# A change to a kernel

A Trainium2 kernel in raw Bass. Each change is traced through the code before it is run; then its result is given, and at the end why.

## The inputs

From the reference program:

~~~python
D_MODEL = 1024
BATCH = 1
SEQ = 256
DEPTH = 1
N_HEADS_DIL = 6
N_HEADS_MOBA = 6
N_HEADS_MEM = 4
N_HEADS_MIX = N_HEADS_DIL + N_HEADS_MOBA + N_HEADS_MEM
HEAD_DIM = D_MODEL // N_HEADS_MIX
W_DIL = N_HEADS_DIL * HEAD_DIM
W_MOBA = N_HEADS_MOBA * HEAD_DIM
W_MEM = N_HEADS_MEM * HEAD_DIM
MIX_WIDTH = W_DIL + W_MOBA + W_MEM
IN_WIDTH = 3 * W_DIL + 3 * W_MOBA + W_MEM
DIL_CONFIGS = ((128, 1), (512, 4), (2048, 16))
BAND_BLOCK = 128
MOBA_BLOCK = 256
MOBA_TOPK = 3
MOBA_QBLOCK = 128
MEM_LEN = 256
PEER_HEADS = 8
PEER_NKEYS = 128
PEER_EXPERTS = PEER_NKEYS * PEER_NKEYS
PEER_TOPK = 16
PEER_DKEY = 256
PEER_CHUNK = 128
RMS_EPS = 1e-6
NEG_INF = -1e30
DEPTH_2 = 2
RW_HEADS = 8
RW_HEAD = 64
RW_DIM = RW_HEADS * RW_HEAD
RW_LORA_W = 64
RW_LORA_A = 64
RW_LORA_G = 128
RW_SPLITS = [RW_DIM, 2 * RW_DIM, 3 * RW_DIM, 3 * RW_DIM + RW_LORA_W,
             3 * RW_DIM + RW_LORA_W + RW_LORA_A]
SG_GROUPS = 4
SG_CHUNK = 128
SG_GROUP_DIM = 128
AB_MIX_DIM = RW_DIM + SG_DIM
def setup_inputs(seed=0):
    out = dict(first_inputs(seed))
    for name, value in second_inputs(seed + 1).items():
        if name != "x":
            out[name + "_2"] = value
    return out
def setup_inputs(seed=0):
    import zlib
    import numpy as np
    out = dict(_drawn_inputs(seed))
    spreads = {}
    factors = {'qg_dil': 3.283,
     'kg_dil': 3.652,
     'qg_moba': 3.013,
     'kg_moba': 2.864,
     'qg_mem': 2.923,
     'kg_mem': 2.816,
     'og_dil': 2.992,
     'og_moba': 2.738,
     'og_mem': 3.03,
     'rw_w2_2': 5.317,
     'rw_a0_2': 3.235,
     'rw_k_k_2': 4.996,
     'rw_k_a_2': 4.716,
     'rw_gn_g_2': 8.0,
     'rw_gn_b_2': 8.0,
     'sg_ln_g_2': 8.0,
     'sg_ln_b_2': 8.0,
     'mla_q_norm_2': 8.0,
     'mla_kv_norm_2': 8.0,
     'moe_b_group_2': 4.831,
     'moe_b_expert_2': 8.0}
    for name, (base, spread) in spreads.items():
        noise = np.random.default_rng([zlib.crc32(name.encode()), seed]).standard_normal(out[name].shape)
        drawn = base * np.exp(spread * noise) if base else spread * noise
        out[name] = jnp.asarray(drawn.astype(out[name].dtype))
    for name, factor in factors.items():
        out[name] = (out[name] * factor).astype(out[name].dtype)
    return out
~~~

## The kernel

This version passes the check below. Parts that the changes do not touch are left out, as marked.

~~~python
from collections import deque
from contextlib import ExitStack, contextmanager
import math
import numpy as np
import concourse.bass as bass
from concourse import mybir
ALU = mybir.AluOpType
ACT = mybir.ActivationFunctionType
F32 = mybir.dt.float32
F32R = mybir.dt.float32r
U32 = mybir.dt.uint32
AX = mybir.AxisListType.X
P = 128
S = 256
NT = S // P
D = 1024
DC = D // P
# ... lines 18 to 24 left out
PH, PK, TOPK = 8, 128, 16
ROWS = PH * TOPK
# ... lines 27 to 29 left out
GROUP_SLOTS = TOPK
# ... lines 31 to 38 left out
NG, NPG = 4, 8
NE = NG * NPG
FF = 512
PAIRS = 2 * S
# ... lines 43 to 63 left out
    c["iota"] = np.tile(np.arange(PAIRS + P, dtype=np.float32), (P, 1))
# ... lines 65 to 70 left out
    group = np.arange(DC) // 3
# ... lines 72 to 74 left out
    rows, units = np.arange(2 * P // 16)[:, None, None], np.arange(16)[None, :, None]
# ... lines 76 to 97 left out
    at, parts, n = {}, [], 0
    for k, v in c.items():
        v = np.ascontiguousarray(v, dtype=np.float32)
        at[k] = (n, v.shape[1])
# ... lines 102 to 114 left out
    at, n = {}, 0
    for name, _, _, cols in vector_columns():
        at[name] = (n, cols)
# ... lines 118 to 120 left out
    def __init__(self, nc, name):
        self.sem = nc.alloc_semaphore(name=name)
        self.count = self.start = 0
    def up(self, n=1):
        self.count += n
        return self.sem
    def at(self, n):
        return self.start + n
# ... lines 129 to 131 left out
    def __init__(self, k, slots):
        self.k, self.slots = k, slots
        self.sources = []
        self.issued = self.free = 0
        self.rings = []
        self.next = deque((n, None) for n in range(slots))
        self.at, self.turn, self.places = {}, {}, {}
        self.used = [0] * MOST_SLOTS
        self.landed = [Signal(k.nc, f"weights_landed_{slots}_{i}") for i in range(MOST_SLOTS)]
    def add(self, aps):
        first = len(self.sources)
# ... lines 143 to 159 left out
    def view(self, n, kc, cols):
        return self.slot(n)[:, 0:kc * cols].rearrange("p (k n) -> p k n", k=kc)
    def load(self, sp):
        n = self.issued
        i, _ = self.next.popleft()
        self.next.append((i, n))
        self.at[n], self.places[n] = i, self.memory(i)
# ... lines 167 to 174 left out
    def wait_landed(self, pe, n):
        pe.wait_ge(self.landed[self.at[n]].sem, 16 * self.turn[n])
# ... lines 177 to 181 left out
    def prefetch(self, sp, end, first, freed, held=0, most=MOST_SLOTS, used=None):
        used = used or self.k.products
        self.free = end
        for _ in range(most * (end - first + 1)):
# ... lines 186 to 193 left out
    def refill(self, sp, most=MOST_SLOTS):
        for _ in range(most):
# ... lines 196 to 198 left out
class Kernel:
    def __init__(self, nc, dram, ctx):
        self.nc, self.dram, self.ctx, self.allocated = nc, dram, ctx, 0
# ... lines 202 to 205 left out
        self.products = signal("products")
        self.dve_evacuated = signal("dve_evacuated")
        self.act_evacuated = signal("act_evacuated")
        self.dve_step = signal("dve_step")
        self.act_step = signal("act_step")
        self.small_loaded = signal("small_loaded")
        self.x_landed = signal("x_landed")
        self.mem_landed = signal("mem_landed")
        self.masks_landed = signal("masks_landed")
# ... lines 215 to 227 left out
        self.places_ready = signal("places_ready")
        self.scores_ready = signal("scores_ready")
        self.scores_read = signal("scores_read")
        self.shift_ready = signal("shift_ready")
# ... lines 232 to 235 left out
        self.exps_ready = signal("exps_ready")
# ... lines 237 to 255 left out
        self.rows_indexed = signal("rows_indexed")
# ... lines 257 to 301 left out
        self.ps = ctx.enter_context(nc.psum_tensor("banks", [P, 8, 512], F32))
        self.streams = [WeightStream(self, n) for n in (FIRST_SLOTS, SLOTS)]
        self.stream = self.streams[0]
        self.const_at, _ = shape_constants()
# ... lines 306 to 310 left out
        self.slots_T = self.sb("slots_T", [P, 3, S])
# ... lines 312 to 314 left out
        self.stream.rings = [self.sb("weight_ring", [P, self.stream.slots, SLOT], ctx=self.ring_place)]
    def sb(self, name, shape, dt=F32, ctx=None):
        self.allocated += 1
        return (ctx or self.ctx).enter_context(self.nc.sbuf_tensor(f"{name}_{self.allocated}", shape, dt))
# ... lines 319 to 324 left out
    def const(self, name, rows=P):
        a, n = self.const_at[name]
        return self.dram["consts"][0:rows, a:a + n]
    def col(self, name, i, rows=P):
        a, _ = self.col_at[name]
        return self.cols_sb[0:rows, a + i:a + i + 1]
    def cols(self, name, rows=P):
        a, n = self.col_at[name]
        return self.cols_sb[0:rows, a:a + n]
    def v(self, ins):
        ins.then_inc(self.dve_step.up(), 1)
        self.nc.vector.wait_ge(self.dve_step.sem, self.dve_step.count)
# ... lines 337 to 353 left out
def run_products(k, units, tiles=(0, 0), beside=None, loads=(), most=MOST_SLOTS):
# ... lines 355 to 357 left out
    for tile, _, who, copies in units:
# ... lines 359 to 408 left out
def mm(k, out, lhsT, rhs, start=True, stop=True):
    return k.nc.tensor.matmul(out, lhsT, rhs, start=start, stop=stop)
def copy_out(k, out, rows, cols, scale=None, cols0=0, rows0=0):
# ... lines 412 to 421 left out
def token_products(k, xT, kc, tile, cols, c0, width, out, who=None, copy=None):
    units = []
    for tt in range(NT):
        def prod(ps, kk, tt=tt):
# ... lines 426 to 429 left out
        units.append((tile, [lambda ps, kk=kk, prod=prod: prod(ps, kk) for kk in range(kc)],
                      who or "va"[tt % 2], [cp]))
# ... lines 432 to 436 left out
class HighLow:
    PIECES = 4
    def __init__(self, k, tiles, x, c):
        self.k, self.tiles, self.x = k, tiles, x
        self.x_high, self.x_low = (k.sb(f"inputs_{n}", [P, DC, S], F32R, ctx=c)[:, :, :] for n in ("high", "low"))
        self.parts = [k.sb(f"weights_{n}", [P, self.PIECES, 2, 512], F32R, ctx=c) for n in ("high", "low")]
# ... lines 443 to 482 left out
def split_features(k, first, tiles, x, out, scale=None, loads=()):
# ... lines 484 to 539 left out
def norm_and_turn(k, x, gb, loads, products=None, hT=None, out=None, logits=None, eps=1e-5):
    nc = k.nc
    with ExitStack() as c:
# ... lines 543 to 546 left out
        if products:
            xT, first = products
            parts = HighLow(k, [first, first + 1], xT, c)
            done = {(0, 0): 4, (1, 0): 4, (0, 1): 5, (1, 1): 6}
        with k.stage() as block:
# ... lines 552 to 621 left out
            def _(dve):
                v = nc.vector
                def summed(tt, j):
                    if products:
                        dve.wait_ge(k.products.sem, k.products.at(done[tt, j]))
                        k.v(v.scalar_tensor_tensor(out=half_of(tt, j), in0=half_of(tt, j), scalar=ALPHA,
                                                   in1=k.ps[:, 2 * tt + j, :], op0=ALU.mult, op1=ALU.add))
                    v.bn_stats(st[:, tt, j, :], half_of(tt, j) if products else k.ps[:, 2 * tt + j, :]
                               ).then_inc(k.half_summed.up(), 1)
# ... lines 631 to 688 left out
def attention(k, heads, pairs_out, beside=lambda pool, h: None):
# ... lines 690 to 696 left out
    SCORES, DIAGS = LAG + 2, LAG
    with ExitStack() as c:
        sc = k.sb("scores", [P, SCORES, 2 * S], ctx=c)
# ... lines 700 to 705 left out
        with k.stage() as block:
# ... lines 707 to 710 left out
            def _(pe):
                def scores(i):
                    if i >= BANKS:
                        pe.wait_ge(k.exps_ready.sem, k.exps_ready.at(NT * (i - BANKS + 2)))
                    for tt in range(NT):
                        for n in range(len(heads[i][0])):
                            for h in (i, i + 1):
                                q, kt = heads[h][0][n], heads[h][1][n]
                                last = mm(k, score(h, tt), q[:, tt * P:(tt + 1) * P], kt[:, 0:width(h, tt)],
                                          n == 0, n == len(heads[i][0]) - 1)
                                if tt == NT - 1 and n == len(heads[i][0]) - 1:
                                    last.then_inc(k.scores_ready.up(), 1)
# ... lines 723 to 755 left out
            def _(dve):
                v = nc.vector
                def shifted(h):
# ... lines 759 to 826 left out
def first_projections(k, x, tiles, q_T, k_T, vs, masks, biases, groups):
    nc, sb = k.nc, k.sb
    UNITS, VALUES, BANKS, HEADS = 16, 6, 6, 16
    is_q = lambda u: u < 3 or 6 <= u < 9 or u in (12, 13)
    pair = lambda u: (u if u < 3 else u - 3 if u < 9 else u - 6 if u < 14 else u - 8)
# ... lines 832 to 854 left out
    products = {("unit", u): u + 1 for u in range(UNITS)}
# ... lines 856 to 859 left out
    with ExitStack() as c:
# ... lines 861 to 866 left out
        squares = sb("head_squares", [P, 3, S], ctx=c)
# ... lines 868 to 882 left out
        with k.stage() as block:
# ... lines 884 to 897 left out
            def _(pe):
# ... lines 899 to 912 left out
                def unit(u):
                    for turned, first in (("x_turn", 0), ("mem_turn", 14)):
                        if u == first:
                            pe.wait_ge(k.dve_evacuated.sem, k.dve_evacuated.at(served[turned, 3]))
                    src_high, src_low = xT if u < 14 else memT
                    ps = placed_at(("unit", u))
                    pe.wait_ge(k.weights_high.sem, k.weights_high.at(u + 1))
                    for ch in range(DC):
                        mm(k, ps[:, 0:S], part(w_high, u)[:, ch, :], src_high[:, ch, :], ch == 0, False)
                        mm(k, ps[:, 0:S], part(w_high, u)[:, ch, :], src_low[:, ch, :], False, False)
                    pe.wait_ge(k.weights_low.sem, k.weights_low.at(u + 1))
                    for ch in range(DC):
                        last = mm(k, ps[:, 0:S], part(w_low, u)[:, ch, :], src_high[:, ch, :], False, ch == DC - 1)
                    last.then_inc(k.products.up(), 1)
# ... lines 927 to 943 left out
                def summed(u):
                    pe.wait_ge(k.squares_ready.sem, k.squares_ready.at(u + 1))
                    mm(k, k.ps[0:HEADS, BANKS + u // 8, 0:S], sums_of[:, u % 8, :], squares[:, u % 3, :], u % 8 == 0,
                       u % 8 == 7).then_inc(k.sums_ready.up(), 1)
# ... lines 948 to 975 left out
            def _(dve):
# ... lines 977 to 986 left out
                    dve.wait_ge(k.act_evacuated.sem, k.act_evacuated.at(served[("unit", u)]))
# ... lines 988 to 1009 left out
                def weight_low(n):
                    dve.wait_ge(k.weights_high.sem, k.weights_high.at(n + 1))
                    v.tensor_tensor(part(w_low, n), raw(n), part(w_high, n), ALU.subtract).then_inc(k.weights_low.up(), 1)
                dve.wait_ge(k.small_loaded.sem, k.small_loaded.at(16 * 4))
# ... lines 1014 to 1051 left out
            def _(act):
# ... lines 1053 to 1062 left out
                def unit(u):
                    act.wait_ge(k.products.sem, k.products.at(products[("unit", u)]))
                    nc.scalar.activation(dst(u), bank(("unit", u))[:, 0:S], ACT.Copy).then_inc(k.act_evacuated.up(), 1)
                def values(n):
                    _, _, width, c0 = value[n // 2]
                    act.wait_ge(k.products.sem, k.products.at(products[("value", n)]))
                    nc.scalar.activation(vs[:, n % 2, c0:c0 + width], bank(("value", n))[:, 0:width],
                                         ACT.Copy).then_inc(k.act_evacuated.up(), 1)
                def turned_high(item):
                    dve_turns = item[1] + 1 + (4 if item[0] == "mem_turn" else 0)
                    act.wait_ge(k.rows_turned.sem, k.rows_turned.at(dve_turns))
                    for j in range(2):
                        src, gain_, high, _ = turned_of(item, j)
                        nc.scalar.activation(high, src, ACT.Copy, scale=gain_).then_inc(k.inputs_high.up(), 1)
                def weight_high(n):
# ... lines 1078 to 1083 left out
                    nc.scalar.activation(part(w_high, n), raw(n), ACT.Copy).then_inc(k.weights_high.up(), 1)
# ... lines 1085 to 1096 left out
                act.wait_ge(k.shift_ready.sem, k.shift_ready.at(1))
# ... lines 1098 to 1105 left out
                act.wait_ge(k.shift_ready.sem, k.shift_ready.at(2))
# ... lines 1107 to 1110 left out
                act.wait_ge(k.shift_ready.sem, k.shift_ready.at(3))
# ... lines 1112 to 1122 left out
                act.wait_ge(k.shift_ready.sem, k.shift_ready.at(4))
# ... lines 1124 to 1127 left out
                values(3)
                weight_high(27)
# ... lines 1130 to 1136 stand in the diff
        q_T = sb("queries_T", [P, H_MIX // 2, S], ctx=c)
        k_T = sb("keys_T", [P, H_MIX // 2, S], ctx=c)
        masks = sb("attention_constants", [P, 3, P + S], ctx=c)
        biases = sb("dilated_biases", [P, H_DIL, P + S], ctx=c)
        groups = sb("mixed_groups", [P, 3 * (DC + P)], ctx=c)
        group_norm = sb("mixed_group_norms", [3, S], ctx=c)
        first_projections(k, x, tiles, q_T, k_T, vs, masks, biases, groups)
        mixed = sb("mixed_T", [P, DC, S], ctx=c)
        squares = sb("mixed_squares_T", [P, DC, S], ctx=c)
# ... lines 1146 to 1155 left out
        def squared(pool, h):
            if h >= 7 and h % 2 or h == H_MIX - 1:
                for p in range((h - 7) // 2, H_MIX // 2 if h == H_MIX - 1 else (h - 5) // 2):
                    pool.wait_ge(k.heads_taken.sem, k.heads_taken.at(p + 1))
# ... lines 1160 to 1167 stand in the diff
        rows_of = groups[0:3, 3 * DC:].rearrange("p (g n) -> p g n", g=3)
# ... lines 1169 to 1178 stand in the diff
                def projected(tt, j):
                    if tt == 0:
                        k.stream.wait_landed(pe, first + j)
                    w = k.stream.view(first + j, DC, 512)
# ... lines 1183 to 1196 left out
                for ch in range(DC):
                    last = mm(k, k.ps[0:3, 4, 0:S], of_group[:, ch, :], squares[:, ch, :], ch == 0, ch == DC - 1)
                last.then_inc(k.sums_ready.up(), 1)
                pe.wait_ge(k.norms_ready.sem, k.norms_ready.at(1))
                for g in range(3):
                    mm(k, k.ps[:, 5 + g, 0:S], rows_of[:, g, :], group_norm[:, :]).then_inc(k.norms_spread.up(), 1)
                projected(0, 0)
# ... lines 1204 to 1209 stand in the diff
            def _(dve):
                v = nc.vector
                def summed(tt, j):
                    dve.wait_ge(k.products.sem, k.products.at(2 * tt + j + 1))
                    v.tensor_tensor(half_of(tt, j), half_of(tt, j), k.ps[:, 2 * tt + j, :],
                                    ALU.add).then_inc(k.half_summed.up(), 1)
                def scaled(tt):
                    dve.wait_ge(k.row_sums.sem, k.row_sums.at(2 * (tt + 1)))
                    k.v(v.tensor_tensor(f[:, tt, 0:1], f[:, tt, 0:1], f[:, tt, 1:2], ALU.add))
                    v.tensor_scalar(f[:, tt, 0:1], f[:, tt, 0:1], 1.0 / D, 1e-6, ALU.mult,
                                    ALU.add).then_inc(k.shift_ready.up(), 1)
# ... lines 1221 to 1223 left out
                def taken(tt, j):
                    dve.wait_ge(k.rows_turned.sem, k.rows_turned.at(2 * tt + j + 1))
                    gains = k.cols("g_ffn")[:, 4 * j:4 * j + 4].unsqueeze(2).to_broadcast([P, 4, P])
                    v.tensor_tensor(hT[:, 4 * j:4 * j + 4, tt * P:(tt + 1) * P],
                                    k.ps[:, 4 + 2 * tt + j, :].rearrange("p (c n) -> p c n", c=4), gains,
                                    ALU.mult).then_inc(k.dve_evacuated.up(), 1)
                dve.wait_ge(k.sums_ready.sem, k.sums_ready.at(1))
                v.tensor_scalar(group_norm[:, :], k.ps[0:3, 4, 0:S], 1e-6, None, ALU.add).then_inc(k.shift_ready.up(), 1)
                dve.wait_ge(k.norms_rooted.sem, k.norms_rooted.at(1))
                v.reciprocal(group_norm[:, :], group_norm[:, :]).then_inc(k.norms_ready.up(), 1)
                for ch in range(DC):
                    dve.wait_ge(k.norms_spread.sem, k.norms_spread.at(1 + ch // 3))
                    v.scalar_tensor_tensor(out=mixed[:, ch, :], in0=mixed[:, ch, :], scalar=k.col("og_dil", ch),
                                           in1=k.ps[:, 5 + ch // 3, 0:S], op0=ALU.mult,
                                           op1=ALU.mult).then_inc(k.norms_applied.up(), 1)
                summed(0, 0)
                summed(0, 1)
                scaled(0)
# ... lines 1242 to 1248 stand in the diff
            @block.scalar
            def _(act):
                act.wait_ge(k.shift_ready.sem, k.shift_ready.at(1))
                nc.scalar.activation(group_norm[:, :], group_norm[:, :], ACT.Sqrt).then_inc(k.norms_rooted.up(), 1)
                for tt in range(NT):
                    for j in range(2):
                        act.wait_ge(k.half_summed.sem, k.half_summed.at(2 * tt + j + 1))
                        if tt:
                            act.wait_ge(k.row_sums.sem, k.row_sums.at(2 * tt + j - 1))
                        nc.scalar.activation(square[:, j, :], half_of(tt, j), ACT.Square,
                                             accum_out=f[:, tt, j:j + 1]).then_inc(k.row_sums.up(), 1)
                    act.wait_ge(k.shift_ready.sem, k.shift_ready.at(tt + 2))
                    nc.scalar.activation(f[:, tt, 0:1], f[:, tt, 0:1], ACT.Sqrt).then_inc(k.norms_rooted.up(), 1)
def top16(k, lists, between):
    v = k.nc.vector
    steps = [lambda a, b, t, i: v.max(t[:, 0:8], a),
             lambda a, b, t, i: v.max_index(i[:, 0:8], t[:, 0:8], a),
             lambda a, b, t, i: v.match_replace(b, t[:, 0:8], a, -3e38),
             lambda a, b, t, i: v.max(t[:, 8:16], b),
             lambda a, b, t, i: v.max_index(i[:, 8:16], t[:, 8:16], b)]
    for n, step in enumerate(steps):
        for item in lists:
            step(*item).then_inc(k.dve_step.up(), 1)
# ... lines 1272 to 1277 stand in the diff
    def __init__(self, k, c, index, slots):
        self.k, self.index, self.slots = k, index, slots
        self.pick = k.sb("token_of_half", [P, HALF_P], ctx=c)
        self.h = k.sb("h_rows", [P, NT, D], ctx=c)
        self.rows = [k.sb(f"{n}_rows", [P, m, D], ctx=c) for n, m in zip("uv", BUFFERS_OF)]
        self.dots = k.sb("row_dots", [P, ROW_BUFFERS], ctx=c)
        self.squashed = k.sb("row_dots_squashed", [P, ROW_BUFFERS], ctx=c)
        self.gate = k.sb("row_gates", [P, ROW_BUFFERS, HALF_P], ctx=c)
    @staticmethod
    def place(j):
        group, n = divmod(j, GROUP_SLOTS)
        return group % NT, group // NT * GROUP_SLOTS + n
    def landed(self, eng, which, j):
        turn, b = divmod(j, BUFFERS_OF[which])
        eng.wait_ge(self.k.row_landed[which][b], 16 * (turn + 1))
    def gather(self, pool, which, j):
        k, b, (tt, slot) = self.k, j % BUFFERS_OF[which], self.place(j)
        pool.indirect_dma_start(self.rows[which][:, b, :], None, k.dram[("peer_u_rows", "peer_v_rows")[which]],
                                bass.IndirectOffsetOnAxis(ap=self.index[:, tt, slot:slot + 1], axis=0)
                                ).then_inc(k.row_landed[which][b], 16)
# ... lines 1298 to 1313 stand in the diff
    def dot(self, dve, j):
# ... lines 1315 to 1330 left out
        k, b, (tt, slot) = self.k, j % ROW_BUFFERS, self.place(j)
# ... lines 1332 to 1337 left out
    def add(self, pe, j):
        k, b, (tt, slot) = self.k, j % ROW_BUFFERS, self.place(j)
        self.landed(pe, 1, j)
        pe.wait_ge(k.row_gates_ready.sem, k.row_gates_ready.at(j + 1))
        top, low = slice(0, HALF_P), slice(HALF_P, P)
        for tokens, half, places in ((top, 0, top), (low, 0, low), (top, 1, low), (low, 1, top)):
            last = k.nc.tensor.matmul(k.ps[places, 2 * tt + half, :], self.gate[tokens, b, :],
# ... lines 1345 to 1351 stand in the diff
        memT = sb("memory_2_T", [P, DC, S], ctx=c)
        sub = sb("sub_keys_T", [P, 2, PH, PK], ctx=c)
        qT = sb("peer_queries_T", [P, 2, 2, S], ctx=c)
        sc = sb("sub_scores", [P, PH, NT, 2, PK], ctx=c)
        k.stream.more_slots(sb("one_more_first_slot", [P, 1, SLOT], ctx=c))
        units = []
        for h in range(PH):
            for side in range(2):
                units.append(feature_products(k, hT, DC, tiles["w_peer_q"] + h // 2, 512, (2 * (h % 2) + side) * P, P,
                                              [(qT[:, h % 2, side, :], 0, P)], "a"))
# ... lines 1362 to 1365 left out
            units.append((None, prods, "a", [copy_out(k, sc[:, h, :, :, :].rearrange("p t s n -> p (t s n)"), P, 512)]))
        kv = [(sb("xa_k_T", [P, DC, S], ctx=c), sb("xa_v", [P, NT, D], ctx=c)) for _ in range(2)]
        for layer, (k_T, v_rows) in enumerate(kv):
            t0 = tiles["xa_kv"] + 4 * layer
            for j in range(2):
                for m in range(4):
                    units.append(feature_products(k, memT, DC, t0 + j, 512, m * P, P, [(k_T[:, 4 * j + m, :], 0, P)], "a"))
# ... lines 1373 to 1432 stand in the diff
            sp.dma_start(iota[:, :], k.const("iota")[:, 0:TOPK]).then_inc(k.small_loaded.up(16), 16)
            sp.dma_start(memT[:, :, :], k.dram["mem_2_T"]).then_inc(k.small_loaded.up(16), 16)
        def store_kv(sp):
            for layer, (k_T, v_rows) in enumerate(kv):
                sp.wait_ge(k.act_evacuated.sem, k.act_evacuated.at(24 + 12 * (layer + 1)))
# ... lines 1438 to 1451 stand in the diff
        @block.sync
        def _(sp):
            loads(sp)
            k.stream.prefetch(sp, tiles[1], tiles[0], freed, len(units))
            store_kv(sp)
# ... lines 1457 to 1468 left out
        def _(dve):
            done = 0
            def step(limit=g.COUNT):
                nonlocal done
                if done + g.AHEAD < limit or limit == g.COUNT:
                    g.dot(dve, done + g.AHEAD)
                    g.weigh(dve, done)
# ... lines 1476 to 1493 stand in the diff
                step()
        @block.tensor
        def _(pe):
            seen = set()
            def unit(n):
                tile, products, _, _ = units[n]
                if tile is None:
                    pe.wait_ge(k.act_evacuated.sem, k.act_evacuated.at(n))
                elif n >= 4:
                    pe.wait_ge(k.act_evacuated.sem, k.act_evacuated.at(n - 3))
                if tile is not None and tile not in seen:
                    k.stream.wait_landed(pe, tile)
                    seen.add(tile)
# ... lines 1507 to 1522 stand in the diff
                                       (k.ps[0:HALF_P, 2 * tt + 1, :], k.ident[:, HALF_P:], 1),
# ... lines 1524 to 1531 stand in the diff
                    unit(beside[j])
                g.add(pe, j)
        @block.scalar
        def _(act):
            def evacuate(n):
# ... lines 1537 to 1556 stand in the diff
def first_block(k, tiles):
    nc, sb = k.nc, k.sb
# ... lines 1559 to 1566 stand in the diff
def store(k, pairs, wait=True):
    with k.stage() as block:
# ... lines 1569 to 1575 left out
    nc, sb = k.nc, k.sb
# ... lines 1577 to 1589 left out
def rw_shape(k, shapes, name, rows=P):
# ... lines 1591 to 1594 left out
def rwkv_front(k, tiles, hT, cat_T, scratch, AR, rows, decay_end, bonus_v, gates_T, gained_T, shapes, early, late):
    nc, sb = k.nc, k.sb
# ... lines 1597 to 1600 left out
    with ExitStack() as c:
# ... lines 1602 to 1621 left out
        squares = Kt[:, :, :].rearrange("p m (g n) -> p (m g) n", n=P)
# ... lines 1623 to 1630 left out
        place = lambda t, m: t[:, :] if t is lows or t is sgl else t[:, m, :]
        tile_of = lambda u: t0 + (u // 2 if u < 4 else 2 if u < 6 else 3 + (u - 6) // 4)
        freed = {t0: 2, t0 + 1: 4, t0 + 2: 6, t0 + 3: 10, t0 + 4: 14, t0 + 5: 18}
        with k.stage() as block:
# ... lines 1635 to 1638 left out
            def _(pool):
# ... lines 1640 to 1642 left out
                pool.wait_ge(k.small_loaded.sem, k.small_loaded.at(LOADS))
# ... lines 1644 to 1647 left out
            def _(pe):
                def unit(u):
                    t = tile_of(u)
                    if u in (0, 2, 4, 6, 10, 14):
                        k.stream.wait_landed(pe, t)
                    if 6 <= u < 10:
                        pe.wait_ge(k.unit_scaled.sem, k.unit_scaled.at(u - 5))
                    elif u >= 10:
                        pe.wait_ge(k.unit_shifted.sem, k.unit_shifted.at(u - 9))
                    ps = k.ps[:, u % 6, :]
                    if u < 4:
                        w = k.stream.view(t, DC, 512)
                        for kk_ in range(DC):
                            last = mm(k, ps, hT[:, kk_, (u % 2) * P:(u % 2 + 1) * P], w[:, kk_, :], kk_ == 0, kk_ == DC - 1)
                    else:
                        cols, c0 = (256, (u - 4) * P) if u < 6 else (512, (u - 6) % 4 * P)
                        w = k.stream.view(t, DC, cols)
                        for kk_ in range(DC):
                            last = mm(k, ps[:, 0:S], w[:, kk_, c0:c0 + P], hT[:, kk_, :], kk_ == 0, kk_ == DC - 1)
                    last.then_inc(k.products.up(), 1)
# ... lines 1668 to 1674 left out
                def lora(which, b, emptied, n):
                    pe.wait_ge(k.small_loaded.sem, k.small_loaded.at(LOADS))
# ... lines 1677 to 1884 left out
            def _(dve):
                v = nc.vector
                def shifted(u):
# ... lines 1888 to 1976 left out
    nc, sb = k.nc, k.sb
# ... lines 1978 to 2177 left out
def mla_heads(k, hT, t0, ones, trig, swap, mask, q_T, k_T, v):
# ... lines 2179 to 2182 left out
    unit = {name: u for u, name in enumerate(names)}
# ... lines 2184 to 2188 left out
    with ExitStack() as c:
        low = k.sb("mla_low_T", [P, 4, S], ctx=c)
        key = k.sb("mla_key_rope_T", [P, S], ctx=c)
        squares = k.sb("mla_squares", [P, 4, S], ctx=c)
# ... lines 2193 to 2197 left out
        with k.stage() as block:
# ... lines 2199 to 2203 left out
            def _(pe):
# ... lines 2205 to 2220 left out
                def summed(i):
                    ps = begin(f"sum{i}")
                    pe.wait_ge(k.squares_ready.sem, k.squares_ready.at(2 * i + 2))
                    for n in range(2):
                        last = mm(k, ps[:, 0:S], ones, squares[:, 2 * i + n, :], n == 0, n == 1)
                    last.then_inc(k.products.up(), 1)
# ... lines 2227 to 2368 left out
    sb = k.sb
# ... lines 2370 to 2384 left out
    nc, sb = k.nc, k.sb
# ... lines 2386 to 2399 left out
def moe(k, x, layer, tiles, router, logits, hT, gb, loads, ninth, late_slot, hT_out, out):
    nc, sb = k.nc, k.sb
    first = tiles[f"moe{layer}"]
# ... lines 2403 to 2646 left out
    def __init__(self, k, c):
        self.window = k.sb("window_rows_T", [P, 2, DC, W], ctx=c)
        self.silu = k.sb("silu_out", [P, 2, HALF], ctx=c)
        self.hid = k.sb("expert_hidden", [P, 2, HALF], ctx=c)
        self.hid_T = k.sb("expert_hidden_T", [P, 2, 2, P], ctx=c)
        self.outs = k.sb("expert_outputs", [P, 2, 512], ctx=c)
        self.share = k.sb("gate_of_window_row", [P, 2, S], ctx=c)
        self.part = k.sb("gate_parts", [P, 2, S], ctx=c)
UP_BANK, DOWN_BANK, TURN_BANK = 4, 6, 7
def up_products(k, ps, window, flat):
    for ch in range(DC):
# ... lines 2658 to 2662 left out
        last = k.nc.tensor.transpose(ps[:, m * P:(m + 1) * P], hidden_chunk(hid, m), k.ident)
# ... lines 2664 to 2671 left out
    for tt in range(NT):
# ... lines 2673 to 2679 left out
    landed, rows_in, gate, up, silu_in, gated, turned, copied, down, evacuated, parted, shared, combined = (
        nc.alloc_semaphore(name=f"late_{n}_{layer}") for n in
        ("landed", "rows_in", "gate", "up", "silu_in", "gated", "turned", "copied", "down", "evacuated", "parted",
         "shared", "combined"))
# ... lines 2684 to 2888 left out
    nc, sb = k.nc, k.sb
    x = k.x
    with ExitStack() as c:
        spare = sb("gain_bias_h_T", [P, 6 * D], ctx=c)
        gb = spare[:, 0:2 * D].rearrange("p (a n) -> p a n", a=2)
        hT = spare[:, 2 * D:4 * D].rearrange("p (c n) -> p c n", c=DC)
# ... lines 2895 to 2938 left out
        st, tiles = k.stream, {}
# ... lines 2940 to 2943 left out
        tiles["w_out"] = st.add(columns(wt("w_out")))
        tiles["w_peer_q"] = st.add(columns(wt("w_peer_q")))
        for layer in range(2):
            tiles.setdefault("xa_kv", st.add(columns(wt("xa_wkv_2", layer))))
# ... lines 2948 to 2983 left out
    for name, src, rows, n in vector_columns():
# ... lines 2985 to 2994 left out
    dram = {n: nc.dram_tensor(f"in_{n}", a.shape, F32, kind="ExternalInput").ap() for n, a in arrays.items()}
    for n, shape in (("xa_k_T", [2, P, DC, S]), ("xa_v", [2, P, NT, D])):
        dram[n] = nc.dram_tensor(n, shape, F32, kind="Internal").ap()
# ... lines 2998 to 3002 left out
~~~

## The check

Each version is built for the chip and then run in the instruction-level simulator with its race detector on. The run must end, and the outputs must be finite and agree with the reference within bounds. A version can fail by a data race, a semaphore race, a deadlock, NaN or inf, wrong values, a read of memory that it has not written, or a refusal by the build. The simulator fills memory that was never written with NaN and refuses most reads of bytes that still belong to an earlier tile. The race detector takes semaphore waits and drains, with what follows from them, as order. Queue order serves between TensorE's matmuls and transposes, except in the row-tile case below; on another engine it does not order a compute instruction's write after an earlier compute instruction's read, whatever the distance. It also counts as data races, when nothing orders them, two engines on one PSUM bank and 32-partition quadrant, reads included; two matmuls from different row tiles of one tiling mode into one bank and quadrant; and two Pool instructions in which different Q7 cores both read or both write the same 16 partitions, the cores being counted from each operand's start partition. A wait on an engine's compute instruction covers its earlier compute instructions. Most reads of SBUF or PSUM bytes last written under another tensor's name are refused, padding included.

## Change 1, to the kernel above

~~~diff
--- before.py
+++ after.py
@@ -1130,7 +1130,7 @@
                 values(4)
                 values(5)
                 act.wait_ge(k.groups_landed.sem, k.groups_landed.at(16))
-def first_block_attention(k, x, tiles, hT):
+def first_block_attention(k, x, tiles, hT, row_index):
     nc, sb = k.nc, k.sb
     with ExitStack() as c:
         vs = sb("values", [P, NT, HD * H_MIX], ctx=c)
@@ -1160,8 +1160,8 @@
                     nc.gpsimd.tensor_tensor(squares[:, p, :], mixed[:, p, :], mixed[:, p, :],
                                             ALU.mult).then_inc(k.group_squares.up(), 1)
         attention(k, heads, lambda p: mixed[:, p, :], squared)
-        mixed_out(k, x, mixed, squares, groups, group_norm, tiles["w_out"], hT)
-def mixed_out(k, x, mixed, squares, groups, group_norm, first, hT):
+        mixed_out(k, x, mixed, squares, groups, group_norm, tiles["w_out"], hT, row_index)
+def mixed_out(k, x, mixed, squares, groups, group_norm, first, hT, row_index):
     nc = k.nc
     with ExitStack() as c:
         of_group = groups[:, 0:3 * DC].rearrange("p (c g) -> p c g", g=3)
@@ -1169,10 +1169,12 @@
         f = k.sb("x_factors", [P, NT, 2], ctx=c)
         diag = k.sb("x_diagonals", [P, NT, P], ctx=c)
         square = k.sb("x_squares", [P, 2, 512], ctx=c)
+        group = FirstGroup(k, c, first + 2, hT, row_index)
         half_of = lambda tt, j: x[:, tt, j * 512:(j + 1) * 512]
         with k.stage() as block:
             @block.sync
             def _(sp):
+                group.loads(sp)
                 k.stream.prefetch(sp, first + 2, first, {first: 3, first + 1: 4})
             @block.tensor
             def _(pe):
@@ -1204,6 +1206,8 @@
                 projected(0, 1)
                 projected(1, 0)
                 turned(0)
+                group.products(pe)
+                group.score_products(pe)
                 projected(1, 1)
                 turned(1)
             @block.vector
@@ -1242,7 +1246,13 @@
                 summed(1, 0)
                 taken(0, 0)
                 taken(0, 1)
-                summed(1, 1)
+                hooks = 0
+                def between():
+                    nonlocal hooks
+                    hooks += 1
+                    if hooks == 5:
+                        summed(1, 1)
+                group.route(dve, between)
                 scaled(1)
                 taken(1, 0)
                 taken(1, 1)
@@ -1272,6 +1282,106 @@
         if n % 2:
             between()
         v.wait_ge(k.dve_step.sem, k.dve_step.count)
+class KeyRouting:
+    def __init__(self, k, c, iota, row_index, scores):
+        self.k, self.iota, self.row_index, self.scores = k, iota, row_index, scores
+        self.best = k.sb("best_keys", [P, 2, TOPK], ctx=c)
+        self.place = k.sb("best_places", [P, 2, TOPK], U32, ctx=c)
+        self.placef = k.sb("best_places_float", [P, 2, TOPK], ctx=c)
+        self.pair = k.sb("pair_sums", [P, TOPK * TOPK], ctx=c)
+        self.spare = k.sb("spare", [P, 2, TOPK * TOPK], ctx=c)
+        self.ps_top = k.sb("pair_best", [P, TOPK], ctx=c)
+        self.ps_at = k.sb("pair_places", [P, TOPK], U32, ctx=c)
+        self.digit = k.sb("pair_digits", [P, 2, TOPK], U32, ctx=c)
+        self.digitf = k.sb("pair_digits_float", [P, 2, TOPK], ctx=c)
+        self.tot = k.sb("gate_sums", [P, 1], ctx=c)
+        self.rows = k.slots_T[:, :, :].rearrange("p n (t j) -> p t n j", t=NT)
+    @staticmethod
+    def slots(group):
+        h, tt = divmod(group, NT)
+        return h, tt, slice(h * TOPK, (h + 1) * TOPK)
+    def route(self, dve, group, between, scored, shifted):
+        k, v, rows = self.k, self.k.nc.vector, self.rows
+        best, place, placef, pair, spare, ps_top, ps_at, digit, digitf = (
+            self.best, self.place, self.placef, self.pair, self.spare, self.ps_top, self.ps_at, self.digit, self.digitf)
+        hots = [P, TOPK, TOPK]
+        h, tt, of = self.slots(group)
+        dve.wait_ge(k.act_evacuated.sem, k.act_evacuated.at(scored))
+        top16(k, [(self.scores(h, tt, s), spare[:, s, 0:PK], best[:, s, :], place[:, s, :]) for s in range(2)], between)
+        k.v(v.tensor_copy(placef[:, :, :], place[:, :, :]))
+        k.v(v.tensor_tensor(pair[:, :].rearrange("p (a b) -> p a b", a=TOPK),
+                            best[:, 0, :].unsqueeze(2).to_broadcast(hots), best[:, 1, :].unsqueeze(1).to_broadcast(hots),
+                            ALU.add))
+        top16(k, [(pair[:, :], spare[:, 0, :], ps_top[:, :], ps_at[:, :])], between)
+        k.v(v.tensor_scalar(digit[:, 0, :], ps_at[:, :], 4, None, ALU.logical_shift_right))
+        k.v(v.tensor_scalar(digit[:, 1, :], ps_at[:, :], TOPK - 1, None, ALU.bitwise_and))
+        k.v(v.tensor_copy(digitf[:, :, :], digit[:, :, :]))
+        between()
+        for s in range(2):
+            hot = spare[:, s, :].rearrange("p (j a) -> p j a", a=TOPK)
+            k.v(v.tensor_tensor(hot, digitf[:, s, :].unsqueeze(2).to_broadcast(hots),
+                                self.iota.unsqueeze(1).to_broadcast(hots), ALU.is_equal))
+            k.v(v.tensor_tensor(hot, hot, placef[:, s, :].unsqueeze(1).to_broadcast(hots), ALU.mult))
+            k.v(v.tensor_reduce(rows[:, tt, s, of], hot, AX, ALU.add))
+            between()
+        v.scalar_tensor_tensor(self.row_index[:, tt, of], rows[:, tt, 0, of], float(PK), rows[:, tt, 1, of], ALU.mult,
+                               ALU.add).then_inc(k.rows_indexed.up(), 1)
+        v.tensor_tensor(rows[:, tt, 2, of], ps_top[:, :], ps_top[:, 0:1].to_broadcast([P, TOPK]),
+                        ALU.subtract).then_inc(shifted.up(), 1)
+    def normalise(self, dve, group):
+        k, v, tot = self.k, self.k.nc.vector, self.tot
+        _, tt, of = self.slots(group)
+        dve.wait_ge(k.exps_ready.sem, k.exps_ready.at(group + 1))
+        e = self.rows[:, tt, 2, of]
+        k.v(v.tensor_reduce(tot[:, :], e, AX, ALU.add))
+        k.v(v.reciprocal(tot[:, :], tot[:, :]))
+        k.v(v.tensor_scalar(e, e, tot[:, :], None, ALU.mult))
+    def exponentials(self, act, group):
+        k = self.k
+        _, tt, of = self.slots(group)
+        if group:
+            act.wait_ge(k.shift_ready.sem, k.shift_ready.at(group))
+        k.nc.scalar.activation(self.rows[:, tt, 2, of], self.rows[:, tt, 2, of], ACT.Exp).then_inc(k.exps_ready.up(), 1)
+class FirstGroup:
+    def __init__(self, k, c, tile, hT, row_index):
+        self.k, self.tile, self.hT = k, tile, hT
+        self.sub = k.sb("first_sub_keys_T", [P, 2, PK], ctx=c)
+        self.q = k.sb("first_queries_T", [P, 2, P], ctx=c)
+        self.sc = k.sb("first_scores", [P, 2, PK], ctx=c)
+        self.iota = k.sb("first_iota_16", [P, TOPK], ctx=c)
+        self.routing = KeyRouting(k, c, self.iota[:, :], row_index, lambda h, tt, side: self.sc[:, side, :])
+    def loads(self, sp):
+        k = self.k
+        for n in range(2):
+            sp.dma_start(self.sub[:, n, :], k.dram[f"subkeys_T_{n + 1}"][:, 0, :]).then_inc(k.masks_landed.up(16), 16)
+        sp.dma_start(self.iota[:, :], k.const("iota")[:, 0:TOPK]).then_inc(k.small_loaded.up(16), 16)
+    def products(self, pe):
+        k = self.k
+        k.stream.wait_landed(pe, self.tile)
+        w = k.stream.view(self.tile, DC, 512)
+        pe.wait_ge(k.dve_evacuated.sem, k.dve_evacuated.at(2))
+        for side in range(2):
+            for ch in range(DC):
+                last = mm(k, k.ps[:, 4, side * P:(side + 1) * P], w[:, ch, side * P:(side + 1) * P], self.hT[:, ch, 0:P],
+                          ch == 0, ch == DC - 1)
+        last.then_inc(k.places_ready.up(), 1)
+    def score_products(self, pe):
+        k = self.k
+        pe.wait_ge(k.masks_landed.sem, k.masks_landed.at(32))
+        pe.wait_ge(k.act_evacuated.sem, k.act_evacuated.at(1))
+        for side in range(2):
+            last = mm(k, k.ps[:, 5, side * PK:(side + 1) * PK], self.q[:, side, :], self.sub[:, side, :])
+        last.then_inc(k.places_ready.up(), 1)
+    def evacuate(self, act):
+        k = self.k
+        for n, out in enumerate((self.q, self.sc)):
+            act.wait_ge(k.places_ready.sem, k.places_ready.at(n + 1))
+            k.nc.scalar.activation(out[:, :, :].rearrange("p s n -> p (s n)"), k.ps[:, 4 + n, 0:2 * P],
+                                   ACT.Copy).then_inc(k.act_evacuated.up(), 1)
+    def route(self, dve, between):
+        k = self.k
+        dve.wait_ge(k.small_loaded.sem, k.small_loaded.at(16))
+        self.routing.route(dve, 0, between, 2, k.dve_evacuated)
 class GatheredRows:
     AHEAD = 1
     COUNT = NT * ROWS
@@ -1298,16 +1408,16 @@
     def gather_u(self, pool, j):
         k = self.k
         if j < self.COUNT:
-            if j % GROUP_SLOTS == 0:
-                pool.wait_ge(k.rows_indexed.sem, k.rows_indexed.at(j // GROUP_SLOTS + 1))
+            if j and j % GROUP_SLOTS == 0:
+                pool.wait_ge(k.rows_indexed.sem, k.rows_indexed.at(j // GROUP_SLOTS))
             if j >= ROW_BUFFERS:
                 pool.wait_ge(k.u_rows_used.sem, k.u_rows_used.at(j - ROW_BUFFERS + 1))
             self.gather(pool, 0, j)
     def gather_v(self, pool, j):
         k = self.k
         if j < self.COUNT:
-            if j % GROUP_SLOTS == 0:
-                pool.wait_ge(k.rows_indexed.sem, k.rows_indexed.at(j // GROUP_SLOTS + 1))
+            if j and j % GROUP_SLOTS == 0:
+                pool.wait_ge(k.rows_indexed.sem, k.rows_indexed.at(j // GROUP_SLOTS))
             if j >= BUFFERS_OF[1]:
                 pool.wait_ge(k.v_rows_used.sem, k.v_rows_used.at(j - BUFFERS_OF[1] + 1))
             self.gather(pool, 1, j)
@@ -1345,7 +1455,7 @@
                                       self.rows[1][tokens, j % BUFFERS_OF[1], half * 512:(half + 1) * 512],
                                       start=False, stop=slot == ROWS - 1, skip_group_check=True)
         last.then_inc(k.v_rows_used.up(), 1)
-def peer(k, x, hT, tiles):
+def peer(k, x, hT, tiles, row_index):
     nc, sb = k.nc, k.sb
     with ExitStack() as c:
         iota = sb("iota_16", [P, TOPK], ctx=c)
@@ -1373,60 +1483,8 @@
             for j in range(2):
                 units += token_products(k, memT, DC, t0 + 2 + j, 512, 0, 512,
                                         lambda tt, j=j, v_rows=v_rows: v_rows[:, tt, 512 * j:512 * (j + 1)], "a")
-        hots = [P, TOPK, TOPK]
-        best = sb("best_keys", [P, 2, TOPK], ctx=c)
-        place = sb("best_places", [P, 2, TOPK], U32, ctx=c)
-        placef = sb("best_places_float", [P, 2, TOPK], ctx=c)
-        pair = sb("pair_sums", [P, TOPK * TOPK], ctx=c)
-        spare = sb("spare", [P, 2, TOPK * TOPK], ctx=c)
-        ps_top = sb("pair_best", [P, TOPK], ctx=c)
-        ps_at = sb("pair_places", [P, TOPK], U32, ctx=c)
-        digit = sb("pair_digits", [P, 2, TOPK], U32, ctx=c)
-        digitf = sb("pair_digits_float", [P, 2, TOPK], ctx=c)
-        rows = k.slots_T[:, :, :].rearrange("p n (t j) -> p t n j", t=NT)
-        tot = sb("gate_sums", [P, 1], ctx=c)
-        row_index = sb("row_index", [P, NT, ROWS], U32, ctx=c)
-        gathered = GatheredRows(k, c, row_index, rows)
-        def slots(group):
-            h, tt = divmod(group, NT)
-            return h, tt, slice(h * TOPK, (h + 1) * TOPK)
-        def route(dve, group, between):
-            v = nc.vector
-            h, tt, of = slots(group)
-            dve.wait_ge(k.act_evacuated.sem, k.act_evacuated.at(3 * h + 3))
-            top16(k, [(sc[:, h, tt, s, :], spare[:, s, 0:PK], best[:, s, :], place[:, s, :]) for s in range(2)], between)
-            k.v(v.tensor_copy(placef[:, :, :], place[:, :, :]))
-            k.v(v.tensor_tensor(pair[:, :].rearrange("p (a b) -> p a b", a=TOPK),
-                                best[:, 0, :].unsqueeze(2).to_broadcast(hots), best[:, 1, :].unsqueeze(1).to_broadcast(hots),
-                                ALU.add))
-            top16(k, [(pair[:, :], spare[:, 0, :], ps_top[:, :], ps_at[:, :])], between)
-            k.v(v.tensor_scalar(digit[:, 0, :], ps_at[:, :], 4, None, ALU.logical_shift_right))
-            k.v(v.tensor_scalar(digit[:, 1, :], ps_at[:, :], TOPK - 1, None, ALU.bitwise_and))
-            k.v(v.tensor_copy(digitf[:, :, :], digit[:, :, :]))
-            between()
-            for s in range(2):
-                hot = spare[:, s, :].rearrange("p (j a) -> p j a", a=TOPK)
-                k.v(v.tensor_tensor(hot, digitf[:, s, :].unsqueeze(2).to_broadcast(hots),
-                                    iota[:, :].unsqueeze(1).to_broadcast(hots), ALU.is_equal))
-                k.v(v.tensor_tensor(hot, hot, placef[:, s, :].unsqueeze(1).to_broadcast(hots), ALU.mult))
-                k.v(v.tensor_reduce(rows[:, tt, s, of], hot, AX, ALU.add))
-                between()
-            v.scalar_tensor_tensor(row_index[:, tt, of], rows[:, tt, 0, of], float(PK), rows[:, tt, 1, of], ALU.mult,
-                                   ALU.add).then_inc(k.rows_indexed.up(), 1)
-            v.tensor_tensor(rows[:, tt, 2, of], ps_top[:, :], ps_top[:, 0:1].to_broadcast([P, TOPK]),
-                            ALU.subtract).then_inc(k.shift_ready.up(), 1)
-        def normalise(dve, group):
-            v = nc.vector
-            _, tt, of = slots(group)
-            dve.wait_ge(k.exps_ready.sem, k.exps_ready.at(group + 1))
-            e = rows[:, tt, 2, of]
-            k.v(v.tensor_reduce(tot[:, :], e, AX, ALU.add))
-            k.v(v.reciprocal(tot[:, :], tot[:, :]))
-            k.v(v.tensor_scalar(e, e, tot[:, :], None, ALU.mult))
-        def exponentials(act, group):
-            _, tt, of = slots(group)
-            act.wait_ge(k.shift_ready.sem, k.shift_ready.at(group + 1))
-            nc.scalar.activation(rows[:, tt, 2, of], rows[:, tt, 2, of], ACT.Exp).then_inc(k.exps_ready.up(), 1)
+        gathered = GatheredRows(k, c, row_index, k.slots_T[:, :, :].rearrange("p n (t j) -> p t n j", t=NT))
+        routing = KeyRouting(k, c, iota[:, :], row_index, lambda h, tt, side: sc[:, h, tt, side, :])
         def loads(sp):
             for n in range(2):
                 sp.dma_start(sub[:, n, :, :], k.dram[f"subkeys_T_{n + 1}"]).then_inc(k.masks_landed.up(16), 16)
@@ -1438,14 +1496,14 @@
                 sp.dma_start(k.dram["xa_k_T"][layer], k_T[:, :, :]).then_inc(k.rows_stored.up(16), 16)
                 sp.dma_start(k.dram["xa_v"][layer], v_rows[:, :, :]).then_inc(k.rows_stored.up(16), 16)
             sp.wait_ge(k.rows_stored.sem, k.rows_stored.at(64))
-        gather_and_route(k, x, hT, gathered, units, (tiles["w_peer_q"], tiles["xa_kv"] + 8), loads, route, normalise,
-                         exponentials, store_kv)
-def gather_and_route(k, x, hT, g, units, tiles, loads, route, normalise, exponentials, store_kv):
+        gather_and_route(k, x, hT, gathered, units, (tiles["w_peer_q"], tiles["xa_kv"] + 8), loads, routing, store_kv)
+def gather_and_route(k, x, hT, g, units, tiles, loads, routing, store_kv):
     nc = k.nc
-    EARLY, EVERY = 6, 5
+    EARLY, EVERY, SOON = 3, 5, (3, 6, 9)
     groups = g.COUNT // GROUP_SLOTS
     freed = {unit[0]: n + 1 for n, unit in enumerate(units)}
-    beside = {EVERY * (n + 1): EARLY + n for n in range(len(units) - EARLY)}
+    beside = {j: EARLY + n for n, j in enumerate(SOON)}
+    beside |= {SOON[-1] + EVERY * (n + 1): EARLY + len(SOON) + n for n in range(len(units) - EARLY - len(SOON))}
     assert max(beside) < g.COUNT - EVERY
     routed = {}
     with k.stage() as block:
@@ -1476,18 +1534,17 @@
                     done += 1
             nc.vector.tensor_tensor(g.pick[:, :], k.ident[:, 0:HALF_P], k.ident[:, HALF_P:],
                                     ALU.add).then_inc(k.dve_step.up(), 1)
+            routing.normalise(dve, 0)
             dve.wait_ge(k.small_loaded.sem, k.small_loaded.at(32))
-            route(dve, 0, lambda: None)
-            normalise(dve, 0)
             dve.wait_ge(k.rows_copied.sem, k.rows_copied.at(4))
             for j in range(g.AHEAD):
                 g.dot(dve, j)
             for group in range(1, groups):
-                route(dve, group, lambda: step(group * GROUP_SLOTS))
+                routing.route(dve, group, lambda: step(group * GROUP_SLOTS), 3 * (group // NT) + 3, k.shift_ready)
                 routed[done + g.AHEAD] = group
                 for _ in range(3):
                     step(group * GROUP_SLOTS)
-                normalise(dve, group)
+                routing.normalise(dve, group)
                 while done < group * GROUP_SLOTS:
                     step()
             while done < g.COUNT:
@@ -1507,16 +1564,12 @@
                 for product in products:
                     last = product(k.ps[:, 4 + n % 4, :])
                 last.then_inc(k.products.up(), 1)
-            for n in range(2):
-                unit(n)
-            pe.wait_ge(k.masks_landed.sem, k.masks_landed.at(32))
-            unit(2)
             for tt in range(NT):
                 for ch in range(DC):
                     last = nc.tensor.transpose(k.ps[:, 2 * tt + ch // 4, ch % 4 * P:(ch % 4 + 1) * P],
                                                hT[:, ch, tt * P:(tt + 1) * P], k.ident)
                 last.then_inc(k.rows_turned.up(), 1)
-            unit(3)
+            unit(0)
             pe.wait_ge(k.rows_copied.sem, k.rows_copied.at(4))
             for tt in range(NT):
                 for out, tokens, j in ((k.ps[:, 2 * tt, :], k.ident, 0),
@@ -1524,8 +1577,9 @@
                                        (k.ps[HALF_P:, 2 * tt + 1, :], k.ident[:, 0:HALF_P], 1)):
                     nc.tensor.matmul(out, tokens, x[:, tt, j * 512:(j + 1) * 512],
                                      start=True, stop=False, skip_group_check=True)
-            for n in range(4, EARLY):
-                unit(n)
+            unit(1)
+            pe.wait_ge(k.masks_landed.sem, k.masks_landed.at(32))
+            unit(2)
             pe.wait_ge(k.small_loaded.sem, k.small_loaded.at(32))
             for j in range(g.COUNT):
                 if j in beside:
@@ -1537,20 +1591,17 @@
                 act.wait_ge(k.products.sem, k.products.at(n + 1))
                 for copy in units[n][3]:
                     copy(nc.scalar, k.ps[:, 4 + n % 4, :]).then_inc(k.act_evacuated.up(), 1)
-            for n in range(3):
-                evacuate(n)
+            routing.exponentials(act, 0)
             for tt in range(NT):
                 act.wait_ge(k.rows_turned.sem, k.rows_turned.at(tt + 1))
                 for j in range(2):
                     nc.scalar.activation(g.h[:, tt, j * 512:(j + 1) * 512], k.ps[:, 2 * tt + j, :],
                                          ACT.Copy).then_inc(k.rows_copied.up(), 1)
-            evacuate(3)
-            exponentials(act, 0)
-            for n in range(4, EARLY):
+            for n in range(EARLY):
                 evacuate(n)
             for j in range(g.COUNT):
                 if j in routed:
-                    exponentials(act, routed[j])
+                    routing.exponentials(act, routed[j])
                 g.squash(act, j)
                 if j - g.AHEAD - 1 in beside:
                     evacuate(beside[j - g.AHEAD - 1])
@@ -1559,8 +1610,9 @@
     x = k.x
     with ExitStack() as c:
         hT = sb("peer_input_T", [P, DC, S], ctx=c)
-        first_block_attention(k, x, tiles, hT)
-        peer(k, x, hT, tiles)
+        row_index = sb("row_index", [P, NT, ROWS], U32, ctx=c)
+        first_block_attention(k, x, tiles, hT, row_index)
+        peer(k, x, hT, tiles, row_index)
     k.ring_place.close()
     k.stream = k.streams[1]
     k.place_ring()
~~~

### Trace

1. Hunks in order.
- `first_block_attention` and `mixed_out` take a new `row_index` argument.
- `mixed_out` builds `FirstGroup(k, c, first + 2, hT, row_index)`. This adds SBUF tensors (sub keys, q, sc, iota and the routing scratch). Sync calls `group.loads(sp)` before its prefetch.
- The PE block of `mixed_out` gains `group.products(pe)` and `group.score_products(pe)` between `turned(0)` and `projected(1, 1)`, on banks 4 and 5, with semaphores `places_ready`, `dve_evacuated`, `masks_landed`, `act_evacuated`.
- The DVE block replaces `summed(1, 1)` by `group.route(dve, between)`, whose fifth hook runs `summed(1, 1)`.
- New classes `KeyRouting` and `FirstGroup` are added.
- `gather_u` and `gather_v` drop the index wait for group 0 and lower the others by one.
- `peer` drops its local routing. `gather_and_route` has `EARLY` 3 and `SOON` (3, 6, 9), group 0 is no longer routed there, and the PE and ACT starts are reordered.
- `row_index` is allocated in `first_block`.

2. Loads. `masks_landed` rises by 2 × 16 = 32 and `small_loaded` by 16. The consumers wait `masks_landed.at(32)` and `small_loaded.at(16)`, the full totals of those DMAs. The Trainium skill's DMA page says only the full 16 per DMA means landed, and both waits ask for full totals. The destinations `sub[:, n, :]` and `iota` are new tensors written under their own names. This closes for the printed lines.

3. `products`. The weight tile is `first + 2`, the first `w_peer_q` tile if `w_out` adds two. `wait_landed` reads `self.at[n]`, so tile `first + 2` must have been issued. The deciding body of `prefetch` is left out, so this stays unjudged. The input is `self.hT[:, ch, 0:P]`, written by `taken(0, 0)` (chunks 0–3) and `taken(0, 1)` (chunks 4–7), each with one increment of `dve_evacuated`. PE waits `dve_evacuated.at(2)`. Those two also read banks 4 and 5, so bank 4 is free when the matmuls overwrite it. Could the two sides in bank 4 spoil each other's bits? Side 0 finishes its 8 chunks over columns 0:128 before side 1's `start=True` clears the bank's bits. The skill's PSUM page says only bits are cleared, not data, so side 0 keeps its values. The last matmul raises `places_ready` to 1.

4. `score_products`. PE waits `masks_landed.at(32)`, then `pe.wait_ge(k.act_evacuated.sem, k.act_evacuated.at(1))`, and then reads `self.q`. Who raises `act_evacuated` to 1 in this stage? The only intended source is `FirstGroup.evacuate`:
`for n, out in enumerate((self.q, self.sc)): act.wait_ge(k.places_ready.sem, ...)` then an ACT copy with `.then_inc(k.act_evacuated.up(), 1)`.
Where is `group.evacuate(act)` called? The hunks of `mixed_out` add `group.loads`, `group.products`, `group.score_products` and `group.route`. None adds `group.evacuate`.

5. The ACT block of `mixed_out` is checked line by line, as it is printed without gaps between the DVE hunk and `top16`:
- wait `shift_ready.at(1)`, then Sqrt with an increment of `norms_rooted`;
- for tt, j: wait `half_summed.at(2 * tt + j + 1)`, for tt=1 also `row_sums`, then Square with an increment of `row_sums`;
- wait `shift_ready.at(tt + 2)`, then Sqrt with an increment of `norms_rooted`.
Its increments are `norms_rooted` and `row_sums` only. It ends with `norms_rooted`, and `def top16` follows directly. Numbering from line 1249 (`@block.scalar`) to 1271 (the `step(*item)` line) accounts for every line, so no call is hidden there.

6. Could another engine supply the increment? Printed DVE increments in this stage are `half_summed`, `shift_ready`, `dve_evacuated`, `norms_ready`, `norms_applied`, `dve_step` and `rows_indexed`. Printed PE increments are `sums_ready`, `norms_spread` and `places_ready`. Lines 1183–1196 (PE) and 1221–1223 (DVE, the tail of `scaled`) are left out. The names in use point them at `products`, `rows_turned` and the diagonal, and no printed wait in the old `mixed_out` used `act_evacuated`. Could an older count meet `at(1)`? `at(n)` is `self.start + n`, and waits such as `products.at(2 * tt + j + 1)` make it relative to the stage. Where `start` is set is left out, but those waits would be meaningless otherwise.

7. Trip by hand. Sync loads everything. PE runs the group sums, norms, `projected(0, 0)`, `(0, 1)`, `(1, 0)`, `turned(0)` and the new `products`, then stops at `act_evacuated >= start + 1` with the semaphore at `start`. DVE runs `summed(1, 0)`, `taken(0, 0)` and `taken(0, 1)`, then enters `route`: `small_loaded` passes and `dve.wait_ge(k.act_evacuated.sem, k.act_evacuated.at(scored))` with scored = 2 stops it before any hook. ACT squares tt=1, j=0 and then waits `half_summed.at(4)`, which `summed(1, 1)` alone raises. That call sits behind the stopped DVE, and its `products` wait of 4 sits behind the stopped PE. All three engines hold for ever, on any schedule.

8. Would the DVE hook count otherwise be right? `top16` calls `between` at n = 1 and 3, so two calls each over two runs make 4, and the explicit `between()` is the fifth. Then `summed(1, 1)` runs and `half_summed` becomes 4. `route` raises `dve_evacuated` to 3 through `shifted`, after PE's wait of 2. This is no fault of its own.

9. `gather_and_route`. `rows_indexed` now starts with group 1, matching `j // GROUP_SLOTS`. For j = 16 the wait is 1, and for j = 255 it is 15. `exponentials` for group 1 waits `shift_ready.at(1)`, the first increment by group 1. `scored` for group 1 is 3 and `EARLY` gives 3 evacuations. Group 2 needs 6, and units 3, 4 and 5 are issued at j = 3, 6 and 9 and evacuated by j = 11, while group 2 is routed once 16 rows are done. Units number 24 + 24 = 48, so the last `beside` is 9 + 5·42 = 219 < 251, and the assert holds.

10. Space. The visible growth in `mixed_out` is about 3 KiB for q, sub and sc, about 4 KiB of routing scratch, and 1 KiB for `row_index`. The total cannot be formed from the printed lines, so it is not summed.

11. Weighing. The certain fault is the missing ACT side of `FirstGroup`: `act_evacuated` is awaited at 1 by PE and at 2 by DVE, and nothing printed in the stage raises it. It is met in the first kernel block, before `peer`, on every schedule. The uncalled `evacuate` would also leave `q` and `sc` unwritten, but the waits stop PE and DVE before either is read. The remaining doubts, the prefetch of tile `first + 2` and the space, are only possibilities. The forecast is a deadlock.

Verdict before the run: it deadlocks (chance of passing: 2 in 100).

### Result

The version deadlocked.

~~~text
DeadlockException: Deadlock detected!
simulate(): machine quiescent with 52 timeline(s) still parked — deadlock:
  core 0 I-1692: parked on SemWait { wait: SyncWait { sync_type: semaphore, id: 100, ant_name: Some("products"), wait_mode: sem_ge_imm, wait_value: Some(32), wait_reg: None }, receive_overhead_ns: 0 }
  core 0 I-1770: parked on SemWait { wait: SyncWait { sync_type: semaphore, id: 102, ant_name: Some("act_evacuated"), wait_mode: sem_ge_imm, wait_value: Some(23), wait_reg: None }, receive_overhead_ns: 29 }
  core 0 I-1831: parked on SemWait { wait: SyncWait { sync_type: semaphore, id: 102, ant_name: Some("act_evacuated"), wait_mode: sem_ge_imm, wait_value: Some(24), wait_reg: None }, receive_overhead_ns: 7 }
[cut]
~~~

## Trying a fix

Step 4 found it: `FirstGroup.evacuate` is never called. `act_evacuated` 23 is PE's `at(1)` and 24 DVE's `at(scored)`, from a start of 22; `products` 32 is likely Sync's prefetch. ACT must evacuate after the tt=0 root and before `half_summed.at(4)`.

~~~diff
--- before.py
+++ after.py
@@ -1270,4 +1270,6 @@
                     act.wait_ge(k.shift_ready.sem, k.shift_ready.at(tt + 2))
                     nc.scalar.activation(f[:, tt, 0:1], f[:, tt, 0:1], ACT.Sqrt).then_inc(k.norms_rooted.up(), 1)
+                    if tt == 0:
+                        group.evacuate(act)
 def top16(k, lists, between):
     v = k.nc.vector
~~~

ACT roots tt=0 first, so `turned(0)` and both `taken` calls can proceed; the two copies then release PE and DVE, and the fifth hook supplies `half_summed` 4. Both copies read banks 4 and 5 only after their products. PE stood at 23, so tile `first + 2` had landed. Space already passed the build. The remaining risk is a hidden fault in `gather_and_route` or in left-out waits, which looks small. Chance of passing: 88 in 100.

The patched version passed the check.

The pass confirms that the call cures the fault: `q` and `sc` are now written (the patched version was not run on a chip). ACT's tt=1 square now waits behind both copies; before `half_summed.at(4)`, at tt=1, j=1, would also do. The cause's "after the tt=0 root" rests on left-out lines, as does giving 23 to PE and 24 to DVE, since the printed message names no engine.

## Why change 1 failed

The rule comes from the code: a semaphore wait needs an increment that some engine reaches, and that increment may not stand behind work which the waiting engine still owes. Before the change no printed line of `mixed_out` waited on `act_evacuated`, and group 0's scores were evacuated by calls of `evacuate(n)` in `gather_and_route`.

A chip would hang too: the Trainium skill's page on debugging hangs names unsatisfiable semaphore waits as a cause.

The trace in hindsight. The forecast was right. Step 4 decided it, and step 5 showed the printed ACT block complete. One sentence of step 9 is false: `gather_u` and `gather_v` wait on `rows_indexed` only when `j % GROUP_SLOTS == 0`, so j = 255 has no such wait, and the wait for 15 comes at j = 240. It does not touch the forecast. Step 7's "Sync loads everything" was a guess over the left-out `prefetch` body: `freed` gives `first + 1: 4`, so Sync likely waits for the fourth product. Step 6 rested partly on left-out PE and DVE lines; the deadlock and the one-call repair in the patched version bear out that they supply no such increment. The pass settles step 3's doubt over tile `first + 2`; step 10's over space was settled when the failing version was built and reached the simulator.

To carry over. When a change adds a helper class whose methods each belong to one engine, check that every method is called in that engine's block, and that a call which feeds another engine's wait stands ahead of any wait that depends on what the waiting engine does only after its own wait.
